# A change to a kernel

A Trainium2 kernel in raw Bass for eight cores. Each change is traced through the code before it is run; then its result is given, and at the end why.

## The inputs

From the reference program:

~~~python
D_MODEL = 1024
BATCH = 1
SEQ = 1024
DEPTH = 1
HEAD_DIM = 64
SWA_Q_HEADS = 8
SWA_KV_HEADS = 2
SWA_GROUP = SWA_Q_HEADS // SWA_KV_HEADS
WINDOW = 128
BLOCK = 128
FOX_HEADS = 8
ROPE_THETA = 10000.0
SWA_Q_W = SWA_Q_HEADS * HEAD_DIM
SWA_KV_W = SWA_KV_HEADS * HEAD_DIM
FOX_W = FOX_HEADS * HEAD_DIM
MIX_WIDTH = SWA_Q_W + FOX_W
IN_PROJ_W = SWA_Q_W + 2 * SWA_KV_W + 3 * FOX_W + FOX_HEADS
PEER_HEADS = 8
PEER_N_KEYS = 128
PEER_N_EXPERTS = PEER_N_KEYS ** 2
PEER_QUERY_DIM = 256
PEER_HALF = PEER_QUERY_DIM // 2
PEER_TOPK = 16
PEER_CHUNK = 128
PLE_DIM = 256
RMS_EPS = 1e-6
kernel_name = "hymba_swa_fox_peer_layer"
_drawn_inputs = setup_inputs
def setup_inputs(seed: int = 0) -> dict:
    key = jax.random.key(seed)
    ks = jax.random.split(key, 20)
    f32 = jnp.float32
    D = D_MODEL
    def nrm(k, shape, scale):
        return jax.random.normal(k, shape, f32) * scale
    def gain(k, shape):
        return 1.0 + 0.02 * jax.random.normal(k, shape, f32)
    return {
        "x": jax.random.normal(ks[0], (BATCH, SEQ, D), f32),
        "p": jax.random.normal(ks[1], (DEPTH, BATCH, SEQ, PLE_DIM), f32),
        "norm_mix_g": gain(ks[2], (DEPTH, D)),
        "w_in": nrm(ks[3], (DEPTH, D, IN_PROJ_W), D ** -0.5),
        "b_forget": jax.random.uniform(ks[4], (DEPTH, FOX_HEADS), f32, 1.0, 4.0),
        "sinks": nrm(ks[5], (DEPTH, SWA_Q_HEADS), 0.5),
        "g_out_a": gain(ks[6], (DEPTH, SWA_Q_W)),
        "g_out_b": gain(ks[7], (DEPTH, FOX_W)),
        "w_out": nrm(ks[8], (DEPTH, MIX_WIDTH, D), MIX_WIDTH ** -0.5),
        "norm_ffn_g": gain(ks[9], (DEPTH, D)),
        "w_query": nrm(ks[10], (DEPTH, D, PEER_HEADS * PEER_QUERY_DIM), D ** -0.5),
        "sub_keys": nrm(ks[11], (DEPTH, 2, PEER_N_KEYS, PEER_HALF), PEER_HALF ** -0.5),
        "expert_u": nrm(ks[12], (DEPTH, PEER_N_EXPERTS, D), D ** -0.5),
        "expert_v": nrm(ks[13], (DEPTH, PEER_N_EXPERTS, D), PEER_HEADS ** -0.5),
        "norm_ple_g": gain(ks[14], (DEPTH, D)),
        "w_ple_gate": nrm(ks[15], (DEPTH, D, D), D ** -0.5),
        "w_ple_proj": nrm(ks[16], (DEPTH, PLE_DIM, D), PLE_DIM ** -0.5),
        "norm_final_g": gain(ks[17], (D,)),
    }
def setup_inputs(seed=0):
    import zlib
    import numpy as np
    out = dict(_drawn_inputs(seed))
    spreads = {}
    factors = {'sinks': 7.428,
     'g_out_a': 10.719,
     'g_out_b': 11.135,
     'norm_ffn_g': 10.625,
     'norm_ple_g': 64.0,
     'norm_final_g': 8.299}
    for name, (base, spread) in spreads.items():
        noise = np.random.default_rng([zlib.crc32(name.encode()), seed]).standard_normal(out[name].shape)
        drawn = base * np.exp(spread * noise) if base else spread * noise
        out[name] = __import__('jax').numpy.asarray(drawn.astype(out[name].dtype))
    for name, factor in factors.items():
        out[name] = (out[name] * factor).astype(out[name].dtype)
    return out
~~~

## The kernel

This version passes the check below. Parts that the changes do not touch are left out, as marked.

~~~python
from contextlib import ExitStack
import numpy as np
import concourse.bass as bass
from concourse import mybir
F32 = mybir.dt.float32
F32R = mybir.dt.float32r
BF16 = mybir.dt.bfloat16
U32 = mybir.dt.uint32
ACT = mybir.ActivationFunctionType
ALU = mybir.AluOpType
AX = mybir.AxisListType
NCORES = 8
P = 128
# ... lines 14 to 16 left out
D = 1024
DC = D // P
HALF = 512
HEAD = 64
SWA_HEADS, SWA_KV, FOX_HEADS = 8, 2, 8
PAIRS = 4
# ... lines 23 to 29 left out
PEER_HEADS, KEYS, TOPK = 8, 128, 16
SEL = PEER_HEADS * TOPK
# ... lines 32 to 36 left out
def spread(ap, at, n):
    shape = list(ap.shape)
    return ap.unsqueeze(at).broadcast_to(shape[:at] + [n] + shape[at:])
def joined(ap):
    return ap.rearrange("p a b -> p (a b)")
class Tools:
    def __init__(self, nc):
        self.nc, self.held = nc, []
    def sem(self, name):
        self.held.append(self.nc.alloc_semaphore(name=name))
        return self.held[-1]
# ... lines 48 to 53 left out
    def sb(self, ctx, name, shape, dt=F32, side="left"):
        return ctx.enter_context(self.nc.sbuf_tensor(name, shape, dt, side=side))
    def ps(self, ctx, name, shape, dt=F32):
        return ctx.enter_context(self.nc.psum_tensor(name, shape, dt))
class Chain:
    def __init__(self, engine, sem):
        self.engine, self.sem, self.n = engine, sem, 0
# ... lines 61 to 64 left out
def three_passes(pe, out, lhs_hi, lhs_lo, rhs_hi, rhs_lo, first=True, last=True):
# ... lines 66 to 68 left out
class Pieces:
    VALUES, QUERIES, KEYS = range(0, DC), range(DC, 2 * DC), range(2 * DC, 2 * DC + PAIRS)
    N = KEYS.stop
    RAW, SLOTS = 5, 3
    def __init__(self, tl, first, ctx, d):
# ... lines 74 to 78 left out
        self.loaded = first.sems("piece_loaded", self.N - 1) + [tl.sem("piece_last_loaded")]
# ... lines 80 to 86 left out
        self.raw = tl.sb(self.raw_ctx, "piece_raw", [P, self.RAW, D], F32, "right")
# ... lines 88 to 109 left out
    def load(self, sp, p):
        if self.RAW <= p < self.N - 1:
            self.wait_split(sp, p - self.RAW)
        sp.dma_start(self.held(p), self.source(p)).then_inc(self.loaded[p], 16)
    def gain_keys(self, pool, p):
        pool.wait_ge(self.loaded[p], 16)
        rows = self.held(p).rearrange("p (k f) -> p k f", k=DC)
        pool.tensor_tensor(rows, rows, spread(self.gain[:], 2, P), ALU.mult).then_inc(self.gained, 1)
    def split_hi(self, act, p):
        act.wait_ge(self.loaded[p], 16)
        if p >= DC + self.SLOTS:
            act.wait_ge(self.used, p - DC - self.SLOTS + 1)
        if p in self.KEYS:
            act.wait_ge(self.gained, p - self.KEYS.start + 1)
            act.copy(self.parts(p)[0], self.held(p)).then_inc(self.hi_ready, 1)
        else:
            act.mul(self.parts(p)[0], self.held(p), self.row_gain(p)).then_inc(self.hi_ready, 1)
    def split_lo(self, engine, p):
        hi, lo = self.parts(p)
        engine.wait_ge(self.hi_ready, p + 1)
        if p in self.KEYS:
            q = engine.tensor_tensor(lo, self.held(p), hi.bitcast(F32), ALU.subtract)
        else:
            q = engine.scalar_tensor_tensor(out=lo, in0=self.held(p), scalar=self.row_gain(p), in1=hi.bitcast(F32),
                                            op0=ALU.mult, op1=ALU.subtract)
        q.then_inc(self.last_lo_ready if p == self.N - 1 else self.lo_ready, 1)
# ... lines 136 to 139 left out
def values_and_queries(nc, tl, d, const, banks, h, v, swa_k, queries, xt_hi, xt_lo, rstd, pieces):
# ... lines 141 to 147 left out
    with ExitStack() as ctx:
# ... lines 149 to 180 left out
        def _(sp):
# ... lines 182 to 208 left out
            sp.dma_start(const["ident"][:], d["ident"][:, :]).then_inc(ident_loaded, 16)
            sp.wait_ge(ident_loaded, 16)
        @block.scalar
        def _(act):
            def hi(i):
                act.wait_ge(xt_loaded[i], 16)
                act.copy(xt_hi[:, :, cols(i)], xt_in[:, i % XT]).then_inc(hi_ready, 1)
# ... lines 216 to 244 left out
            for p in range(EARLY.stop, pieces.KEYS.start + pieces.SLOTS):
                pieces.split_hi(act, p)
        @block.vector
        def _(dve):
            def lo(i):
                dve.wait_ge(hi_ready, i + 1)
                dve.tensor_tensor(xt_lo[:, :, cols(i)], xt_in[:, i % XT], xt_hi[:, :, cols(i)].bitcast(F32),
                                  ALU.subtract).then_inc(lo_ready, 1)
# ... lines 253 to 256 left out
            def keep(i):
# ... lines 258 to 261 left out
                if t >= PREV:
                    dve.tensor_scalar(v[:, t, 0:V_FOX], o[:, 0, 0:V_FOX], rstd[:, t:t + 1], None, ALU.mult)
                    dve.tensor_scalar(swa_k[:, t - PREV, :], o[:, 1, V_PART:V_PART + P], rstd[:, t:t + 1], None, ALU.mult)
                keep_fox_values(dve, v, rstd, t, joined(o)).then_inc(out_read, 1)
            def split(which):
                for p in which:
                    pieces.split_lo(dve, p)
# ... lines 269 to 285 left out
            split(range(EARLY.stop, pieces.KEYS.start))
            dve.wait_ge(pieces.used, DC)
            dve.tensor_scalar(queries[:], joined(out[Q_TURN % OUTS]), rstd[:, OWN:OWN + 1], None, ALU.mult) \
                .then_inc(out_read, 1)
            split(pieces.KEYS[:pieces.SLOTS])
            keep(NB - 2)
        @block.gpsimd
        def _(pool):
# ... lines 294 to 296 left out
            for p in pieces.KEYS[:pieces.SLOTS]:
                pieces.gain_keys(pool, p)
        @block.tensor
        def _(pe):
            def bank_free(turn):
                if turn >= OUTS:
                    pe.wait_ge(out_read, turn - OUTS + 1)
# ... lines 304 to 318 left out
            def own_queries():
                bank_free(Q_TURN)
                for k in range(DC):
                    pieces.wait_split(pe, DC + k)
                    w = pieces.parts(DC + k)
                    for n in range(2):
                        now = slice(n * HALF, (n + 1) * HALF)
                        q = three_passes(pe, out[Q_TURN % OUTS][:, n, :], xt_hi[:, k, cols(0)], xt_lo[:, k, cols(0)],
                                         w[0][:, now], w[1][:, now], k == 0, k == DC - 1)
# ... lines 328 to 338 left out
def keys_and_decay(nc, tl, ctx, d, const, banks, xt_hi, xt_lo, rstd, v, swa_k, queries, pieces, att, scratch):
# ... lines 340 to 352 left out
    z, z_neg, neg_abs, e, soft, low, log_f, after = (
        tl.sb(ctx, f"kd_{n}", [P, NB, FOX_HEADS])
        for n in ("z", "z_neg", "neg_abs", "e", "soft", "low", "log_f", "after"))
# ... lines 356 to 362 left out
    turned = banks["turned"][:].rearrange("p (a c) t -> p a c t", a=2)
# ... lines 364 to 383 left out
    turned_ready = tl.sem("kd_turned_ready")
# ... lines 385 to 392 left out
    def halves(u):
        return slice(u * HEAD, (u + 1) * HEAD)
    def heads_of(kind, part, u, half):
        if kind == SWA:
            return att["swa_q_" + part][halves(half), u * PAIRS:(u + 1) * PAIRS, :]
        return att["fox_q_" + part][halves(half), :, :].rearrange("p (c u) t -> p c u t", u=2)[:, :, u, :]
# ... lines 399 to 405 left out
    def keep_head_lo(dve, c, u):
        k = att["fox_k"][2 * c + u]
        dve.tensor_tensor(k[halves(1 - u), :], keys_f32[halves(u), :], k[halves(u), :].bitcast(F32),
                          ALU.subtract).then_inc(lo_read, 1)
    def keep_head_hi(act, c, u):
        act.copy(att["fox_k"][2 * c + u][halves(u), :], keys_f32[halves(u), :]).then_inc(hi_read, 1)
# ... lines 412 to 418 left out
    def sync(sp):
        pieces.load(sp, pieces.N - 1)
        for to, src in ((bias, d["b_forget"].partition_broadcast(P)), (later, d["later"][:, :]),
# ... lines 422 to 425 left out
            sp.dma_start(to[:], src).then_inc(small_loaded, 16)
        sp.wait_ge(filled, 3)
        sp.wait_ge(parts_ready, 1)
        for rows, n, part in ((att["key_rows"], 0, key_hi), (att["key_rows"], 1, key_lo),
                              (query_rows, 2, query_hi), (query_rows, 3, query_lo)):
            sp.dma_start(rows[n * FOX_HEADS:(n + 1) * FOX_HEADS, :].bitcast(F32), part[:].bitcast(F32)) \
                .then_inc(placed, 16)
        sp.wait_ge(placed, 64)
    def scalar(act):
# ... lines 435 to 446 left out
        act.copy(rstd_row[:, 0:HALF], turned[:, 0].rearrange("p c t -> p (c t)")).then_inc(row_ready, 1)
# ... lines 448 to 450 left out
        act.copy(token_sums[:], total[:, 0, 0:NB * FOX_HEADS]).then_inc(sums_kept, 1)
        act.wait_ge(turned_ready, 1)
        for kind in (FOX, SWA):
            for u in range(2):
                for to in range(2):
                    q = act.mul(heads_of(kind, "hi", u, to), turned[halves(u), kind, :, :], SCALE)
# ... lines 457 to 459 left out
    def gpsimd(pool):
        pool.wait_ge(rstd_split, 1)
        for part, of in ((rstd_diag_hi, rstd_hi), (rstd_diag_lo, rstd_lo)):
            pool.tensor_tensor(part[:], spread(const["ident"][:], 1, NB), spread(of[:].bitcast(F32), 2, P), ALU.mult) \
# ... lines 464 to 468 left out
        pieces.split_lo(pool, pieces.N - 1)
        pool.wait_ge(placed, 64)
        pool.wait_ge(small_loaded, 16 * N_SMALL)
        pool.tensor_tensor(att["fox_rows"][:], spread(query_rows[:].bitcast(F32), 1, FOX_HEADS),
                           spread(head_pick[:], 2, P), ALU.mult).then_inc(masked, 1)
    def vector(dve):
        chain = Chain(dve, step)
        def scale(c):
# ... lines 477 to 479 left out
            dve.tensor_tensor(keys_f32[:], joined(out[c % 2][:]), rstd_row[:], ALU.mult) \
                .then_inc(scaled_ready, 1)
        def rotate(x, heads, block_of, to):
            n = heads * HEAD
            view = x.rearrange("p (g s f) -> p g s f", g=heads, s=2)
            part = partner[:, to, 0:n].rearrange("p (g s f) -> p g s f", g=heads, s=2)
            for s in range(2):
                now = slice(s * HEAD // 2, (s + 1) * HEAD // 2)
                dve.tensor_tensor(part[:, :, s, :], view[:, :, 1 - s, :], spread(sin[:, block_of, now], 1, heads),
                                  ALU.mult)
            chain.step(dve.tensor_tensor(straight[:, to, 0:n].rearrange("p (g f) -> p g f", g=heads),
                                         x.rearrange("p (g f) -> p g f", g=heads),
                                         spread(cos[:, block_of, :], 1, heads), ALU.mult))
            dve.tensor_tensor(x, straight[:, to, 0:n], partner[:, to, 0:n], ALU.add).then_inc(rotated, 1)
        keep_fox_values(dve, v, rstd, VALUES_ORDER[-1], joined(banks["turned"][:]))
        chain.step(dve.tensor_copy(rstd_hi[:], rstd[:]))
        dve.tensor_tensor(rstd_lo[:], rstd[:], rstd_hi[:].bitcast(F32), ALU.subtract).then_inc(rstd_split, 1)
        dve.tensor_copy(att["ident16"][:], const["ident"][:])
        dve.wait_ge(small_loaded, 16 * N_SMALL)
        chain.step(dve.tensor_tensor(z[:], v[:, :, V_FORGET:V_KEEP], spread(bias[:], 1, NB), ALU.add))
        dve.tensor_scalar(low[:], z[:], 0.0, None, ALU.min)
        chain.step(dve.tensor_scalar(z_neg[:], z[:], -1.0, None, ALU.mult))
# ... lines 502 to 504 left out
        chain.step(dve.tensor_tensor(log_f[:], low[:], soft[:], ALU.subtract))
# ... lines 506 to 512 left out
        dve.tensor_copy(rstd_row[:, HALF:T], turned[:, 1].rearrange("p c t -> p (c t)")).then_inc(row_ready, 1)
# ... lines 514 to 519 left out
        dve.tensor_scalar(att["neg_sinks"][:], att["sinks"][:], -1.0, None, ALU.mult)
# ... lines 521 to 524 left out
        chain.step(dve.tensor_tensor(key_lo[:], sums[:], key_hi[:].bitcast(F32), ALU.subtract))
        own = slice(OWN * P, T)
        dve.tensor_scalar(query_hi[:], key_hi[:, own].bitcast(F32), -1.0, None, ALU.mult)
        dve.tensor_scalar(query_lo[:], key_lo[:, own].bitcast(F32), -1.0, None, ALU.mult).then_inc(parts_ready, 1)
        dve.wait_ge(turned_ready, 1)
        for kind in (FOX, SWA):
            dve.wait_ge(q_hi_ready, (FOX, SWA).index(kind) + 1)
            for u in range(2):
                for to in range(2):
                    q = dve.scalar_tensor_tensor(out=heads_of(kind, "lo", u, to), in0=turned[halves(u), kind, :, :],
                                                 scalar=SCALE, in1=heads_of(kind, "hi", u, u).bitcast(F32),
                                                 op0=ALU.mult, op1=ALU.subtract)
# ... lines 537 to 544 left out
        for g in range(2):
            q = dve.tensor_tensor(att["swa_k"][halves(1 - g), g, :], total[halves(g), 0, 0:2 * P],
                                  att["swa_k"][halves(g), g, :].bitcast(F32), ALU.subtract)
        q.then_inc(swa_k_ready, 1)
        scale(3)
    def tensor(pe):
        def keys(c):
            p = pieces.KEYS[c]
# ... lines 553 to 556 left out
            for n in range(2):
                now = slice(n * HALF, (n + 1) * HALF)
                for k in range(DC):
                    rows = slice(k * P, (k + 1) * P)
                    q = three_passes(pe, out[c % 2][:, n, :], w[0][:, rows], w[1][:, rows],
                                     xt_hi[:, k, now], xt_lo[:, k, now], k == 0, k == DC - 1)
# ... lines 563 to 566 left out
        for n in range(2):
            for part in (rstd_diag_hi, rstd_diag_lo):
                q = pe.matmul(turned[:, n].rearrange("p c t -> p (c t)"), ones[:],
                              part[:, n * NB // 2:(n + 1) * NB // 2].rearrange("p b t -> p (b t)"),
                              start=(part is rstd_diag_hi), stop=(part is rstd_diag_lo))
# ... lines 572 to 579 left out
        for c in range(2 * PAIRS):
            q = pe.transpose(turned[:, c // PAIRS, c % PAIRS, :], queries[:, c * P:(c + 1) * P], const["ident"][:])
        q.then_inc(turned_ready, 1)
        pe.wait_ge(sums_kept, 1)
        for t in range(NB):
            q = pe.transpose(total[0:FOX_HEADS, t // (NB // 2), t % (NB // 2) * P:(t % (NB // 2) + 1) * P],
                             token_sums[:, t * FOX_HEADS:(t + 1) * FOX_HEADS], const["ident"][:])
# ... lines 587 to 590 left out
        for b in range(2):
            q = pe.transpose(total[:, 0, b * P:(b + 1) * P], swa_k[:, b, :], const["ident"][:])
# ... lines 593 to 599 left out
def attention(nc, tl, ctx, const, v, att, ready, keep_last, keys_used, banks, mixed, h, w, loaded, norms, ahead):
# ... lines 601 to 613 left out
    turn = banks["turned"]
# ... lines 615 to 617 left out
    scored, max_ready, prob, turned, taken = (
        per_unit(n) for n in ("scored", "max_ready", "prob", "turned", "taken"))
# ... lines 620 to 625 left out
    masks, ident16, ident = att["masks"], att["ident16"], const["ident"]
# ... lines 627 to 630 left out
    act_t, halves = norms["act_t"], [slice(n * HALF, (n + 1) * HALF) for n in range(2)]
    product_of = (banks["wide"], banks["y"])
    OUT = 0
    def turned_at(i):
        return banks["small"][:, 0, i * P:(i + 1) * P] if i < len(EARLY) else turn[:, 2 * (i - len(EARLY)), :]
    def sync(sp):
        sp.wait_ge(*keys_used)
        for to, src, arrived in ahead:
            sp.dma_start(to, src).then_inc(arrived, 16)
        for u in (*FOX, SWA):
            sp.wait_ge(scored[u], PAIRS)
    def vector(dve):
# ... lines 643 to 659 left out
        def take_fox(u, c):
            dve.wait_ge(turned[u], c + 1)
            dve.tensor_copy(fox_turned[:, u, :, :], turn[:]).then_inc(taken[u], 1)
        def take(u, c):
# ... lines 664 to 672 left out
            dve.wait_ge(turned[u], c + 1)
            dve.tensor_copy(swa_turned[:], turn[:].rearrange("p (h b) q -> p h b q", b=4)[:, :, 0:2, :]) \
# ... lines 675 to 677 left out
        for c in range(PAIRS):
# ... lines 679 to 689 left out
            dve.tensor_tensor(mixed[:, fox_at:fox_at + 2 * HEAD].rearrange("p (h d) -> p h d", d=HEAD),
                              o[:, 0:2, :], spread(inv[:, 0:2], 2, HEAD), ALU.mult)
            swa = mixed[:, 0:SWA_HEADS * HEAD].rearrange("p (u c d) -> p u c d", u=2, d=HEAD)
            dve.tensor_tensor(swa[:, :, c, :], o[:, 2:4, :], spread(inv[:, 2:4], 2, HEAD),
                              ALU.mult).then_inc(o_read, 1)
        dve.wait_ge(loaded["row_gains"], 16)
        dve.wait_ge(mixed_turned, 2)
        for i, k in enumerate(LATE[2:]):
            q = dve.tensor_scalar(act_t[:, k, :], turned_at(len(EARLY) + 2 + i), w["row_gains"][:, OUT, k:k + 1], None,
                                  ALU.mult)
# ... lines 700 to 703 left out
        for n in range(2):
            for g in range(2):
                dve.wait_ge(norms["wide_ready"], 2 * n + g + 1)
                q = dve.scalar_tensor_tensor(out=h[:, halves[n]], in0=product_of[g][:, n, :],
                                             scalar=norms["rstd"][:, OUT, g:g + 1], in1=h[:, halves[n]],
                                             op0=ALU.mult, op1=ALU.add)
# ... lines 710 to 712 left out
            q.then_inc(norms["h_ready"], 1)
    def scalar(act):
        for c in range(PAIRS):
            for u in FOX:
                act.wait_ge(max_ready[u], c + 1)
                if c:
                    act.wait_ge(turned[u], c)
# ... lines 720 to 725 left out
            if c:
                act.wait_ge(turned[SWA], c)
# ... lines 728 to 735 left out
        act.wait_ge(loaded["row_gains"], 16)
        for part, chunks in enumerate((EARLY, LATE[:2])):
            act.wait_ge(mixed_turned, part + 1)
            for i, k in enumerate(chunks):
                q = act.mul(act_t[:, k, :], turned_at(len(EARLY) * part + i), w["row_gains"][:, OUT, k:k + 1])
            q.then_inc(act_t_ready[0], 1)
            if part == 0:
# ... lines 743 to 750 left out
    def tensor(pe):
        def score(u, c):
            if c:
                pe.wait_ge(prob[u], c)
            if u == SWA:
                for g in range(2):
                    for part in ("swa_q_hi", "swa_q_lo"):
                        pe.matmul(swa_s[:, g, :], att[part][:, g * PAIRS + c, :], att["swa_k"][:, g, :],
                                  start=(part == "swa_q_hi"), stop=False)
# ... lines 760 to 766 left out
            for n in range(2):
                now = slice(n * HALF, (n + 1) * HALF)
                out = fox_s[u][:, n, :]
                for part in ("fox_q_hi", "fox_q_lo"):
                    pe.matmul(out, att[part][:, head, :], att["fox_k"][head][:, now],
                              start=(part == "fox_q_hi"), stop=False)
# ... lines 773 to 775 left out
                q = pe.matmul(out, att["fox_rows"][:, head, :], att["key_rows"][:, now], start=False, stop=True)
            q.then_inc(scored[u], 1)
        def turn_probs(u, c):
# ... lines 779 to 783 left out
            if u == SWA:
                for g in range(2):
                    for b in range(2):
                        q = pe.transpose(turn[:, 4 * g + b, :], swa_p[:, g, b * P:(b + 1) * P], ident[:])
            else:
                for b in range(NB):
                    q = pe.transpose(turn[:, b, :], fox_p[:, u, b * P:(b + 1) * P], ident[:])
            q.then_inc(turned[u], 1)
# ... lines 792 to 806 left out
        def turn_mixed(part):
            pe.wait_ge(o_read, PAIRS - 1 + part)
            if part == 0:
                pe.wait_ge(prob[SWA], PAIRS)
            for i, k in enumerate((EARLY, LATE)[part]):
                q = pe.transpose(turned_at(len(EARLY) * part + i), mixed[:, k * P:(k + 1) * P], ident[:])
            q.then_inc(mixed_turned, 1)
        def turn_h():
            pe.wait_ge(norms["h_ready"], 1)
            for k in range(DC // 2):
                q = pe.transpose(turn[:, k, :], h[:, k * P:(k + 1) * P], ident[:])
            q.then_inc(norms["turned_ready"], 1)
        def project(k, n):
            g = k // (DC // 2)
            return pe.matmul(product_of[g][:, n, :], act_t[:, k, :], w["out"][:, k, halves[n]],
# ... lines 822 to 841 left out
        pe.wait_ge(loaded["out"], 16)
# ... lines 843 to 853 left out
        for n in range(2):
            for k in LATE:
                q = project(k, n)
                if k in (LATE[1], LATE[3]):
                    q.then_inc(norms["wide_ready"], 1)
                if (k, n) == (LATE[1], 1):
                    turn_h()
    return {"sync": sync, "vector": vector, "scalar": scalar, "tensor": tensor}
def rest(nc, tl, ctx, d, const, h, banks, norms, mixed, ple, w, loaded, stored, out_dram):
    U_RING = 8
    V_RING = PEER_HEADS
# ... lines 865 to 871 stand in the diff
    BY_TENSOR = [j for j in range(SEL) if j not in BY_VECTOR]
    WHOLE_BY_TENSOR = [j for j in WHOLE if j not in BY_VECTOR]
    ident, eps = const["ident"], const["eps"]
    square, ssq, mean, root, rstd, act_t = (norms[n] for n in ("square", "ssq", "mean", "root", "rstd", "act_t"))
    squared, rooted, rstd_ready, wide_ready, projected, h_ready, h_step = (
        norms[n] for n in ("squared", "rooted", "rstd_ready", "wide_ready", "projected", "h_ready", "h_step"))
    projected_first = norms["early"]
# ... lines 879 to 895 stand in the diff
    top_p = tl.sb(ctx, "top_p", [P, 2, TOPK], U32)
    left = tl.sb(ctx, "left", [P, 2, KEYS])
    pair_sum = tl.sb(ctx, "pair_sum", [P, TOPK, TOPK])
    pair_left = tl.sb(ctx, "pair_left", [P, TOPK * TOPK])
    neg_best = tl.sb(ctx, "neg_best", [P, PEER_HEADS])
    place = tl.sb(ctx, "place", [P, TOPK], U32)
# ... lines 902 to 906 left out
    gate_e = tl.sb(ctx, "gate_e", [P, PEER_HEADS, TOPK])
    gate_sum = tl.sb(ctx, "gate_sum", [P, PEER_HEADS])
    gate_inv = tl.sb(ctx, "gate_inv", [P, PEER_HEADS])
    gate = tl.sb(ctx, "gate", [P, SEL])
    u_rows = tl.sb(ctx, "u_rows", [P, U_RING, D])
    v_rows = w["query"][0][:].rearrange("p c k f -> p c (k f)")
    product = tl.sb(ctx, "product", [P, 2, D], BF16)
    gained = mixed
    dot = tl.sb(ctx, "dot", [P, SEL])
    gelu = tl.sb(ctx, "gelu", [P, SEL])
    coef = tl.sb(ctx, "coef", [P, SEL])
# ... lines 918 to 924 stand in the diff
    ple_out = tl.sem("ple_out")
    ple_ready = tl.sem("ple_ready")
    mean_ready = tl.sem("mean_ready")
    scaled_ready = tl.sems("scaled_ready", 2)
    turned_ready = norms["turned_ready"]
    act_t_ready = tl.sems("act_t_ready", 2)
# ... lines 931 to 944 left out
    gelu_ready = tl.sem("gelu_ready")
    coef_ready = tl.sem("coef_ready")
    diag_ready = tl.sem("diag_ready")
    summed = tl.sem("summed")
    sig_ready = tl.sem("sig_ready")
    part_ready = tl.sem("part_ready")
# ... lines 951 to 960 stand in the diff
    SCORE_AFTER[2 * PEER_HEADS - 1] = (2 * PEER_HEADS - 2, 2 * PEER_HEADS - 1)
    def sync(sp):
        sp.dma_start(w["gate"][:], d["w_ple_gate"].rearrange("(k p) d -> p k d", p=P)).then_inc(loaded["ple_gate"], 16)
        def load_query(c):
            sp.dma_start(w["query"][1][:, c], d["w_query"][PEER_HEADS + c]).then_inc(loaded["query"][2 + c // 4], 16)
        for n, c in enumerate(projected_first):
            sp.wait_ge(projected, n + 1)
            load_query(c)
        sp.wait_ge(wide_ready, 4)
        sp.dma_start(iota[:], d["iota"].partition_broadcast(P)).then_inc(iota_loaded, 16)
        for c in range(PEER_HEADS):
# ... lines 972 to 977 left out
    def gpsimd(pool):
# ... lines 979 to 983 left out
        for j in range(SEL + GROUP):
# ... lines 985 to 990 left out
            if j == GROUP:
                pool.wait_ge(q_ready, PEER_HEADS)
# ... lines 993 to 997 left out
        pool.wait_ge(experts_ready, 2 * PEER_HEADS + 1)
# ... lines 999 to 1005 left out
        for n, cols in enumerate(GATE_COLS):
            pool.wait_ge(h_ready, 4 + n + 1)
            pool.tensor_tensor(gained[:, cols], h[:, cols], w["gain_final"][:, cols], ALU.mult).then_inc(gained_ready, 1)
    def scalar(act):
        done = [2]
        def squares(norm, n, src, cols):
            if done[0] >= 2:
                act.wait_ge(squared, done[0] - 1)
            act.activation(square[:, done[0] % 2, 0:cols.stop - cols.start], src[:, cols], ACT.Square,
                           accum_out=ssq[:, norm, n:n + 1]).then_inc(squared, 1)
            done[0] += 1
        def roots(norm):
            act.wait_ge(mean_ready, norm)
            act.activation(root[:, norm, 0:1], mean[:, norm:norm + 1], ACT.Sqrt, scale=1.0 / D,
                           bias=eps[:, 0:1]).then_inc(rooted, 1)
        def take_turned(i):
            act.wait_ge(turned_ready, 2 * (i - 1) + 1)
            for k in range(DC // 2):
                act.mul(act_t[:, k, :], turned[:, k, :], w["row_gains"][:, i, k:k + 1]).then_inc(act_t_ready[0], 1)
        for n in range(2):
            act.wait_ge(h_ready, n + 1)
# ... lines 1027 to 1030 left out
        for i in range(2 * PEER_HEADS):
# ... lines 1032 to 1034 left out
            act.copy(query[:, i % 2, :], q_out[i % 2]).then_inc(query_ready, 1)
            for j in SCORE_AFTER.get(i, ()):
                act.wait_ge(rstd_ready, FFN + 1)
                act.wait_ge(s_ready, j + 1)
                act.mul(scores[:, j // 2, j % 2, :], s_out[j % 2], rstd[:, FFN, 0:1]).then_inc(scores_ready, 1)
# ... lines 1040 to 1043 left out
        def activate(g):
            at = slice(g * GROUP, (g + 1) * GROUP)
            act.wait_ge(dotted, (g + 1) * GROUP)
            act.activation(gelu[:, at], dot[:, at], ACT.Gelu).then_inc(gelu_ready, 1)
        def diagonals(g):
            act.wait_ge(coef_ready, g + 1)
            for n, j in enumerate(BY_TENSOR):
                if j // GROUP == g:
# ... lines 1052 to 1060 stand in the diff
            activate(2 * i)
            diagonals(2 * i)
# ... lines 1063 to 1080 stand in the diff
        act.activation(const["warm"][:, 3:4], eps[:], ACT.Sigmoid)
        act.wait_ge(rstd_ready, PLE_NORM + 1)
        def sigmoid(n):
            act.wait_ge(wide_ready, 4 + n + 1)
            act.activation(xn[:, GATE_COLS[n]], gate_out[n], ACT.Sigmoid,
                           scale=rstd[:, PLE_NORM, 0:1]).then_inc(sig_ready, 1)
        sigmoid(0)
        for n in range(2):
            sigmoid(n + 1)
            act.wait_ge(h_ready, 4 + n + 1)
            squares(LAST, n, h, GATE_COLS[n])
# ... lines 1092 to 1095 left out
        act.mul(scaled[:, halves[1]], gained[:, halves[1]], rstd[:, LAST, 0:1]).then_inc(scaled_ready[1], 1)
    def vector(dve):
# ... lines 1098 to 1106 left out
        def experts(i, first, bits):
            now = slice(first, first + 8)
            n = 1 << bits
            dve.tensor_scalar(digit_u[:, 0, now], place[:, now], bits, None, ALU.logical_shift_right)
            chain.step(dve.tensor_scalar(digit_u[:, 1, now], place[:, now], n - 1, None, ALU.bitwise_and))
            chain.step(dve.tensor_tensor(pick[:, :, now, 0:n], spread(digit_u[:, :, now], 3, n),
                                         spread(spread(iota[:, 0:n], 1, 8), 1, 2), ALU.is_equal))
            chain.step(dve.tensor_tensor(pick[:, :, now, 0:n], pick[:, :, now, 0:n], spread(top_p[:, :, 0:n], 2, 8),
                                         ALU.mult))
            chain.step(dve.tensor_reduce(key[:, :, now], pick[:, :, now, 0:n], AX.X, ALU.add))
            dve.scalar_tensor_tensor(out=expert[:, i * TOPK + first:i * TOPK + first + 8], in0=key[:, 0, now],
                                     scalar=float(KEYS), in1=key[:, 1, now], op0=ALU.mult,
                                     op1=ALU.add).then_inc(experts_ready, 1)
        def choose(i):
            dve.wait_ge(scores_ready, 2 * i + 2)
            s = [scores[:, i, c, :] for c in range(2)]
# ... lines 1123 to 1128 left out
            chain.step(dve.tensor_tensor(few.rearrange("p (a b) -> p a b", a=8), spread(top_v[:, 0, 0:8], 2, 8),
                                         spread(top_v[:, 1, 0:8], 1, 8), ALU.add))
# ... lines 1131 to 1142 left out
            chain.step(dve.tensor_tensor(pair_sum[:], spread(top_v[:, 0, :], 2, TOPK),
                                         spread(top_v[:, 1, :], 1, TOPK), ALU.add))
# ... lines 1145 to 1148 left out
            dve.tensor_scalar(neg_best[:, i:i + 1], best[:, i, 0:1], -1.0, None, ALU.mult).then_inc(best_ready, 1)
        def half_experts():
            dve.wait_ge(experts_ready, 2 * PEER_HEADS)
            for n in range(2):
                q = dve.tensor_scalar(expert_half[:, n, :], expert[:, SEL - TOPK:SEL], 2.0, float(n), ALU.mult, ALU.add)
            q.then_inc(experts_ready, 1)
        def gates(i):
            dve.wait_ge(gate_e_ready, i + 1)
            dve.reciprocal(gate_inv[:, i:i + 1], gate_sum[:, i:i + 1]).then_inc(gate_inv_ready, 1)
            dve.wait_ge(gate_inv_ready, i + 1)
            dve.tensor_scalar(gate[:, i * TOPK:(i + 1) * TOPK], gate_e[:, i, :], gate_inv[:, i:i + 1], None,
                              ALU.mult).then_inc(gate_ready, 1)
        def coefs(g):
            at = slice(g * GROUP, (g + 1) * GROUP)
# ... lines 1163 to 1173 stand in the diff
                              spread(w["row_gains"][:, i, DC // 2:DC], 2, P), ALU.mult).then_inc(act_t_ready[1], 1)
        take_turned(1)
        whole_norm(FFN)
        dve.wait_ge(loaded["gains"], 32)
        dve.wait_ge(h_ready, 2)
        dve.scalar_tensor_tensor(out=xn[:], in0=h[:], scalar=rstd[:, FFN, 0:1], in1=w["gain_ffn"][:],
                                 op0=ALU.mult, op1=ALU.mult).then_inc(xn_ready, 1)
# ... lines 1181 to 1183 left out
        for i in range(PEER_HEADS):
            for k in range(TOPK):
# ... lines 1186 to 1191 left out
                dve.scalar_tensor_tensor(out=product[:, j % 2, :], in0=u_rows[:, j % U_RING, :], scalar=1.0,
                                         in1=xn[:], op0=ALU.mult, op1=ALU.mult,
                                         accum_out=dot[:, j:j + 1]).then_inc(dotted, 1)
                if k == GROUP - 1:
                    if i == 0:
                        choose(1)
                    gates(i)
            if i + 2 < PEER_HEADS:
# ... lines 1200 to 1214 stand in the diff
        def add_row(j, cols):
            return dve.scalar_tensor_tensor(out=h[:, cols], in0=v_rows[:, j % V_RING, cols], scalar=coef[:, j:j + 1],
                                            in1=h[:, cols], op0=ALU.mult, op1=ALU.add)
        def add_sum(n, steps):
            dve.wait_ge(summed, steps)
            return dve.tensor_tensor(h[:, halves[n]], h[:, halves[n]], y[:, n, :], ALU.add)
        for j in BY_VECTOR:
            dve.wait_ge(v_loaded[j % V_RING], 16 * (j // V_RING + 1))
            h_chain.step(add_row(j, slice(0, D) if j in WHOLE else halves[0]))
            if j in WHOLE:
                h_chain.step(add_sum(1, len(WHOLE_BY_TENSOR)))
        for n, j in enumerate(SPLIT):
            dve.wait_ge(v_half_loaded[n], 16)
            if j < SPLIT[-1]:
                h_chain.step(add_row(j, halves[1]))
            else:
# ... lines 1231 to 1239 stand in the diff
            dve.wait_ge(sig_ready, n + 1)
            dve.tensor_tensor(ple[:, cols], ple[:, cols], xn[:, cols], ALU.mult).then_inc(part_ready, 1)
            dve.wait_ge(part_ready, n + 1)
            dve.tensor_tensor(h[:, cols], h[:, cols], ple[:, cols], ALU.add).then_inc(h_ready, 1)
        dve.wait_ge(h_ready, 4 + len(GATE_COLS))
        dve.scalar_tensor_tensor(out=product[:, 0, cols], in0=h[:, cols], scalar=1.0, in1=h[:, cols], op0=ALU.mult,
                                 op1=ALU.mult, accum_out=ssq[:, LAST, 2:3]).then_inc(last_squared, 1)
        dve.wait_ge(last_squared, 1)
        whole_norm(LAST, len(GATE_COLS))
        dve.wait_ge(gained_ready, 2)
# ... lines 1250 to 1258 stand in the diff
            for k in ks:
                q = pe.matmul(q_out[i % 2], w["query"][i // PEER_HEADS][:, i % PEER_HEADS, k, :], act_t[:, k, :],
                              start=(k == 0), stop=(k == DC - 1))
            if k == DC - 1:
                q.then_inc(q_ready, 1)
        first, second = range(DC // 2), range(DC // 2, DC)
        for k in first:
            pe.wait_ge(act_t_ready[0], k + 1)
            query_product(0, [k])
        pe.wait_ge(h_ready, 2)
        turn(1, h)
        query_product(1, first)
        pe.wait_ge(act_t_ready[1], 1)
        for i in range(2):
            query_product(i, second)
        pe.wait_ge(loaded["keys"], 16)
        for i in range(1, 2 * PEER_HEADS):
# ... lines 1276 to 1284 left out
        pe.wait_ge(loaded["ple"], 32)
# ... lines 1286 to 1288 left out
                              start=(k == 0), stop=(k == PLE // P - 1))
        q.then_inc(ple_out, 1)
        for i, j in enumerate(BY_TENSOR):
            pe.wait_ge(diag_ready, i + 1)
            pe.wait_ge(v_loaded[j % V_RING], 16 * (j // V_RING + 1))
            for n in range(2) if j in WHOLE else range(1):
# ... lines 1295 to 1328 stand in the diff
        @block.sync
        def _(sp):
            for phase in phases:
                if "sync" in phase:
                    phase["sync"](sp)
        @block.scalar
# ... lines 1335 to 1353 left out
def program(nc, d, out):
    with ExitStack() as top:
        tl = Tools(nc)
        whole = top.enter_context(ExitStack())
        const = {"ident": tl.sb(whole, "ident", [P, P]), "eps": tl.sb(whole, "eps", [P, 1]),
                 "warm": tl.sb(whole, "warm", [P, 5])}
        h = tl.sb(whole, "h", [P, D])
        loaded = {n: nc.alloc_semaphore(name=f"{n}_loaded")
                  for n in ("row_gains", "gains", "ple", "out", "keys", "ple_gate")}
        loaded["query"] = [nc.alloc_semaphore(name=f"query_loaded{n}") for n in range(4)]
        stored = nc.alloc_semaphore(name="stored")
        att_ctx = ExitStack()
        v = tl.sb(att_ctx, "v", [P, NB, V_KEEP])
        acts = ExitStack()
        xt_hi = tl.sb(acts, "xt_hi", [P, DC, T], F32R, "right")
        xt_lo = tl.sb(acts, "xt_lo", [P, DC, T], F32R, "right")
        swa_k = tl.sb(acts, "swa_k_tokens", [P, 2, P], F32, "right")
        queries = tl.sb(acts, "queries", [P, D], F32, "right")
        banks = {n: tl.ps(top, n, shape) for n, shape in (
            ("turned", [P, DC, P]), ("wide", [P, 2, HALF]), ("y", [P, 2, HALF]), ("small", [P, 2, HALF]))}
        first = Tools(nc)
        pieces = Pieces(tl, first, acts, d)
        rstd = tl.sb(att_ctx, "rstd_mix", [P, NB])
        values_and_queries(nc, first, d, const, banks, h, v, swa_k, queries, xt_hi, xt_lo, rstd, pieces)
        first.recycle()
# ... lines 1379 to 1381 left out
        scratch_ctx = ExitStack()
# ... lines 1383 to 1385 left out
        scratch_ctx.close()
        with ExitStack() as after_diag:
# ... lines 1388 to 1404 left out
        keys_ctx = ExitStack()
        keys, ready, keep_last = keys_and_decay(nc, tl, keys_ctx, d, const, banks, xt_hi, xt_lo, rstd, v, swa_k, queries,
                                                   pieces, att, scratch)
        keys_ctx.close()
        acts.close()
        late = top.enter_context(ExitStack())
        mixed = tl.sb(late, "mixed", [P, D], F32, "right")
        ple = tl.sb(late, "ple", [P, D], F32, "right")
        w = {n: tl.sb(late, n, [P, D], F32, "right") for n in ("gain_ffn", "gain_final")}
        w["row_gains"] = tl.sb(late, "row_gains", [P, 3, DC], F32, "right")
        w["ple_proj"] = tl.sb(late, "w_ple_proj", [P, PLE // P, D], F32, "right")
        w["p_t"] = tl.sb(late, "p_t", [P, PLE // P, P], F32, "right")
        w["keys"] = tl.sb(late, "sub_keys", [P, 2, KEYS], F32, "right")
        norms = {n: tl.sb(late, n, shape, dt, "right") for n, shape, dt in (
            ("act_t", [P, DC, P], F32), ("square", [P, 2, HALF], BF16), ("ssq", [P, 4, 3], F32), ("mean", [P, 4], F32),
            ("root", [P, 4, 2], F32), ("rstd", [P, 4, 2], F32))}
        query_a = tl.sb(late, "w_query", [P, PEER_HEADS, DC, P], F32, "right")
        early = ExitStack()
        query_b = tl.sb(early, "w_out_then_query", [P, PEER_HEADS, DC, P], F32, "right")
# ... lines 1424 to 1426 left out
        norms.update({n: tl.sem(n) for n in ("squared", "rooted", "rstd_ready", "wide_ready", "projected", "turned_ready",
                                             "h_ready", "h_step")})
        attend = attention(
            nc, tl, att_ctx, const, v, att, ready, keep_last, (pieces.used, DC + PAIRS), banks, mixed, h, w, loaded, norms,
            [(w["row_gains"][:], d["row_gains"][:, :, :], loaded["row_gains"]),
             (w["out"], d["w_out"].rearrange("(k p) d -> p k d", p=P), loaded["out"]),
             *((w[g][:], d[g].partition_broadcast(P), loaded["gains"]) for g in ("gain_ffn", "gain_final")),
             (w["keys"][:], d["sub_keys"].rearrange("c p k -> p c k"), loaded["keys"]),
             *((query_a[:, 4 * n:4 * n + 4], d["w_query"][4 * n:4 * n + 4].rearrange("c p k f -> p c k f"),
                loaded["query"][n]) for n in range(2)),
             (w["ple_proj"][:], d["w_ple_proj"].rearrange("(k p) d -> p k d", p=P), loaded["ple"]),
# ... lines 1438 to 1444 stand in the diff
        return np.ascontiguousarray(a)
    w_in = np.asarray(i["w_in"])[0]
    swa_k0 = SWA_HEADS * HEAD
    swa_v0 = swa_k0 + SWA_KV * HEAD
    fox_q0 = swa_v0 + SWA_KV * HEAD
    fox_k0 = fox_q0 + FOX_HEADS * HEAD
# ... lines 1451 to 1460 left out
    return {
        "norm_mix_g": contiguous(np.asarray(i["norm_mix_g"])[0].reshape(DC, P).T),
        "row_gains": contiguous(np.stack([np.concatenate([i["g_out_a"][0], i["g_out_b"][0]]), i["norm_ffn_g"][0],
# ... lines 1464 to 1467 left out
        "w_q": contiguous(w_in[:, q_cols].reshape(DC, P, D)),
# ... lines 1469 to 1479 left out
def constants():
    row = np.arange(ROWS)
    return {
        "ident": np.eye(P, dtype=np.float32),
# ... lines 1484 to 1494 left out
    before = np.where((k > q) & (core > 0), 0.0, NEG)
# ... lines 1496 to 1502 left out
def kernel(**inputs):
# ... lines 1504 to 1509 left out
    for core in range(NCORES):
        order = [(core + 1 + t) % NB for t in range(NB)]
        own = slice(core * P, (core + 1) * P)
        x = host["x"][0].reshape(NB, P, D)[order]
        maps.append({**shared, **core_constants(core),
                     "x": np.ascontiguousarray(x.reshape(T, D)),
# ... lines 1516 to 1519 left out
    out = nc.dram_tensor("out", (P, D), F32, kind="ExternalOutput").ap()
    program(nc, dram, out)
    r = _run(nc, [{f"in_{n}": a for n, a in m.items()} for m in maps], core_ids=list(range(NCORES)))
    return np.concatenate([r.results[c]["out"] for c in range(NCORES)], 0).reshape(1, T, D)
~~~

## The check

Each version is built for the chip and then run in the instruction-level simulator with its race detector on. The run must end, and the outputs must be finite and agree with the reference within bounds. A version can fail by a data race, a semaphore race, a deadlock, NaN or inf, wrong values, a read of memory that it has not written, or a refusal by the build. The simulator fills memory that was never written with NaN and refuses most reads of bytes that still belong to an earlier tile.

## Change 1, to the kernel above

~~~diff
--- before.py
+++ after.py
@@ -865,7 +865,6 @@
     GROUP = 8
     GROUPS = SEL // GROUP
     DIAGS = GROUP
-    GATE_SPLIT = {i: (2 * i - 2, 2 * i - 1) for i in range(1, 1 + DC // 2)}
     SPLIT = range(SEL - 7, SEL)
     WHOLE = range(SPLIT.start)
     BY_VECTOR = (SPLIT.start - 1, *SPLIT[1:4:2])
@@ -879,17 +878,10 @@
     turned, wide, y = (banks[n] for n in ("turned", "wide", "y"))
     scaled = tl.sb(ctx, "scaled", [P, D])
     xn = tl.sb(ctx, "xn", [P, D])
-    choosing = ExitStack()
-    scores = tl.sb(choosing, "scores", [P, PEER_HEADS, 2, KEYS])
-    choosing.close()
-    act_hi = tl.sb(ctx, "act_hi", [P, DC, P], F32R)
-    act_lo = tl.sb(ctx, "act_lo", [P, DC, P], F32R)
+    scores = tl.sb(ctx, "scores", [P, PEER_HEADS, 2, KEYS])
     diag = tl.sb(ctx, "diag", [P, DIAGS, P])
     best = tl.sb(ctx, "best", [P, PEER_HEADS, TOPK])
-    raw = ExitStack()
-    w["gate"] = tl.sb(raw, "w_gate", [P, DC, D])
-    raw.close()
-    w["gate_lo"] = tl.sb(ctx, "w_gate_lo", [P, DC, D], F32R)
+    w["gate"] = tl.sb(ctx, "w_gate", [P, DC, D])
     query = tl.sb(ctx, "query", [P, 2, P])
     iota = tl.sb(ctx, "iota", [P, TOPK])
     top_v = tl.sb(ctx, "top_v", [P, 2, TOPK])
@@ -918,7 +910,9 @@
     q_out = [x[:, 0, 0:P] for x in (wide, y)]
     s_bank = [banks["small"][:, s, :] for s in range(2)]
     s_out = [b[:, 0:KEYS] for b in s_bank]
+    turned_by_vector = s_bank[1][:, 0:2 * P].rearrange("p (k t) -> p k t", k=2)
     STAY_WARM = 8
+    FIRST, SECOND_BY_SCALAR, SECOND_BY_VECTOR = range(DC // 2), range(DC // 2, DC // 2 + 2), range(DC // 2 + 2, DC)
     GATE_COLS = [slice(0, 3 * P), slice(3 * P, 6 * P), slice(6 * P, D)]
     gate_out = [wide[:, 0, 0:3 * P], wide[:, 1, 0:3 * P], s_bank[0][:, 0:2 * P]]
     iota_loaded = tl.sem("iota_loaded")
@@ -951,10 +945,8 @@
     xn_ready = tl.sem("xn_ready")
     last_squared = tl.sem("last_squared")
     gained_ready = tl.sem("gained_ready")
-    act_hi_ready = tl.sem("act_hi_ready")
-    act_lo_ready = tl.sem("act_lo_ready")
-    gate_hi_ready = tl.sem("gate_hi_ready")
-    gate_lo_ready = tl.sem("gate_lo_ready")
+    gate_act_by_scalar = tl.sem("gate_act_by_scalar")
+    gate_act_by_vector = tl.sem("gate_act_by_vector")
     OUT, FFN, PLE_NORM, LAST = range(4)
     halves = [slice(n * HALF, (n + 1) * HALF) for n in range(2)]
     SCORE_AFTER = {1: (0, 1), **{i: (i - 1,) for i in range(3, 2 * PEER_HEADS)}}
@@ -1052,9 +1044,6 @@
                     if n >= DIAGS:
                         act.wait_ge(summed, n - DIAGS + 1)
                     act.mul(diag[:, n % DIAGS, :], ident[:], coef[:, j:j + 1]).then_inc(diag_ready, 1)
-        def gate_weights_hi(k):
-            act.wait_ge(loaded["ple_gate"], 16)
-            act.mul(w["gate_hi"][:, k, :], w["gate"][:, k, :], w["row_gains"][:, 2, k:k + 1]).then_inc(gate_hi_ready, 1)
         gate_exp(0)
         gate_exp(1)
         for i in range(PEER_HEADS):
@@ -1063,18 +1052,15 @@
             if i == 0:
                 act.wait_ge(ple_out, 1)
                 act.copy(ple[:], joined(wide[:])).then_inc(ple_ready, 1)
-            if i in GATE_SPLIT:
-                for g in GATE_SPLIT[i]:
-                    gate_weights_hi(g)
             activate(2 * i + 1)
             if i + 2 < PEER_HEADS:
                 gate_exp(i + 2)
             diagonals(2 * i + 1)
         act.activation(const["warm"][:, 2:3], eps[:], ACT.Sqrt)
         for n in range(2):
-            now = slice(n * DC // 2, (n + 1) * DC // 2)
             act.wait_ge(turned_ready, 2 + n + 1)
-            act.copy(act_hi[:, now, :], turned[:, now, :]).then_inc(act_hi_ready, 1)
+            for k in (FIRST, SECOND_BY_SCALAR)[n]:
+                act.mul(act_t[:, k, :], turned[:, k, :], w["row_gains"][:, 2, k:k + 1]).then_inc(gate_act_by_scalar, 1)
             act.wait_ge(h_ready, 2 + n + 1)
             squares(PLE_NORM, n, h, halves[n])
         roots(PLE_NORM)
@@ -1163,11 +1149,6 @@
             dve.wait_ge(gelu_ready, g + 1)
             dve.wait_ge(gate_ready, g * GROUP // TOPK + 1)
             dve.tensor_tensor(coef[:, at], gelu[:, at], gate[:, at], ALU.mult).then_inc(coef_ready, 1)
-        def gate_weights_lo(k):
-            dve.wait_ge(gate_hi_ready, k + 1)
-            dve.scalar_tensor_tensor(out=w["gate_lo"][:, k, :], in0=w["gate"][:, k, :],
-                                     scalar=w["row_gains"][:, 2, k:k + 1], in1=w["gate_hi"][:, k, :].bitcast(F32),
-                                     op0=ALU.mult, op1=ALU.subtract).then_inc(gate_lo_ready, 1)
         def take_turned(i):
             dve.wait_ge(turned_ready, 2 * (i - 1) + 2)
             dve.tensor_tensor(act_t[:, DC // 2:DC, :], turned[:, DC // 2:DC, :],
@@ -1200,15 +1181,7 @@
                 choose(i + 2)
             if i + 2 == PEER_HEADS - 1:
                 half_experts()
-            if i in GATE_SPLIT:
-                for g in GATE_SPLIT[i]:
-                    gate_weights_lo(g)
         coefs(GROUPS - 1)
-        def split_lo(n):
-            now = slice(n * DC // 2, (n + 1) * DC // 2)
-            dve.wait_ge(act_hi_ready, n + 1)
-            dve.tensor_tensor(act_lo[:, now, :], turned[:, now, :], act_hi[:, now, :].bitcast(F32),
-                              ALU.subtract).then_inc(act_lo_ready, 1)
         dve.wait_ge(coef_ready, GROUPS)
         h_chain = Chain(dve, h_step)
         h_chain.n = 2
@@ -1231,9 +1204,10 @@
                 add_row(j, halves[1]).then_inc(h_ready, 1)
             if n == 0:
                 add_sum(0, len(BY_TENSOR)).then_inc(h_ready, 1)
-            if n == 2:
-                split_lo(0)
-        split_lo(1)
+        now = slice(SECOND_BY_VECTOR.start, SECOND_BY_VECTOR.stop)
+        dve.wait_ge(turned_ready, 4)
+        dve.tensor_tensor(act_t[:, now, :], turned_by_vector, spread(w["row_gains"][:, 2, now], 2, P),
+                          ALU.mult).then_inc(gate_act_by_vector, 1)
         whole_norm(PLE_NORM)
         dve.wait_ge(ple_ready, 1)
         for n, cols in enumerate(GATE_COLS):
@@ -1250,9 +1224,10 @@
         dve.tensor_scalar(scaled[:, halves[0]], gained[:, halves[0]], rstd[:, LAST, 0:1], None, ALU.mult) \
             .then_inc(scaled_ready[0], 1)
     def tensor(pe):
-        def turn(n, src):
+        def turn(n, src, apart=()):
             for k in range(n * DC // 2, (n + 1) * DC // 2):
-                q = pe.transpose(turned[:, k, :], src[:, k * P:(k + 1) * P], ident[:])
+                to = turned_by_vector[:, k - SECOND_BY_VECTOR.start, :] if k in apart else turned[:, k, :]
+                q = pe.transpose(to, src[:, k * P:(k + 1) * P], ident[:])
             q.then_inc(turned_ready, 1)
         def query_product(i, ks):
             pe.wait_ge(loaded["query"][i // 4], 16 if i < PEER_HEADS else 64)
@@ -1295,34 +1270,27 @@
                 q = pe.matmul(y[:, n, :], diag[:, i % DIAGS, :], v_rows[:, j % V_RING, halves[n]], start=(i == 0),
                               stop=(j == (BY_TENSOR, WHOLE_BY_TENSOR)[n][-1]))
             q.then_inc(summed, 1)
-        pe.wait_ge(gate_lo_ready, DC)
+        pe.wait_ge(loaded["ple_gate"], 16)
         pe.wait_ge(ple_ready, 1)
-        def by_hi(n, ks):
-            for k in ks:
-                for part in ("gate_hi", "gate_lo"):
-                    pe.matmul(gate_out[n], act_hi[:, k, :], w[part][:, k, GATE_COLS[n]],
-                              start=(k == 0 and part == "gate_hi"), stop=False)
-        def by_lo(n, ks):
-            for k in ks:
-                q = pe.matmul(gate_out[n], act_lo[:, k, :], w["gate_hi"][:, k, GATE_COLS[n]],
-                              start=False, stop=(k == DC - 1))
-            return q
+        def gate_product(g, k):
+            return pe.matmul(gate_out[g], act_t[:, k, :], w["gate"][:, k, GATE_COLS[g]],
+                             start=(k == 0), stop=(k == DC - 1))
         pe.wait_ge(h_ready, 3)
         turn(0, h)
         for _ in range(STAY_WARM):
-            pe.matmul(gate_out[-1], w["gate_hi"][:, 0, 0:P], w["gate_hi"][:, 0, GATE_COLS[-1]], start=True, stop=True)
-        pe.wait_ge(act_hi_ready, 1)
+            pe.matmul(gate_out[-1], w["gate"][:, 0, 0:P], w["gate"][:, 0, GATE_COLS[-1]], start=True, stop=True)
+        for k in FIRST:
+            pe.wait_ge(gate_act_by_scalar, k + 1)
+            for g in range(len(GATE_COLS)):
+                gate_product(g, k)
+        pe.wait_ge(h_ready, 4)
+        turn(1, h, SECOND_BY_VECTOR)
+        pe.wait_ge(gate_act_by_scalar, len(FIRST) + len(SECOND_BY_SCALAR))
+        pe.wait_ge(gate_act_by_vector, 1)
         for g in range(len(GATE_COLS)):
-            by_hi(g, first)
-        pe.wait_ge(h_ready, 4)
-        turn(1, h)
-        pe.wait_ge(act_lo_ready, 1)
-        for g in range(len(GATE_COLS)):
-            by_lo(g, first)
-        pe.wait_ge(act_lo_ready, 2)
-        for g in range(len(GATE_COLS)):
-            by_hi(g, second)
-            by_lo(g, second).then_inc(wide_ready, 1)
+            for k in range(DC // 2, DC):
+                q = gate_product(g, k)
+            q.then_inc(wide_ready, 1)
     return {"sync": sync, "vector": vector, "scalar": scalar, "gpsimd": gpsimd, "tensor": tensor}
 def in_turn(nc, *phases):
     with nc.Block() as block:
@@ -1438,7 +1406,6 @@
              (w["p_t"][:], d["p_t"].rearrange("(k p) t -> p k t", p=P), loaded["ple"])])
         att_ctx.close()
         early.close()
-        w["gate_hi"] = tl.sb(late, "w_gate_hi", [P, DC, D], F32R, "right")
         in_turn(nc, keys, attend, rest(nc, tl, late, d, const, h, banks, norms, mixed, ple, w, loaded, stored, out))
 def layouts(i):
     def contiguous(a):
~~~

### Trace

1. The diff, hunk by hunk.
 - `GATE_SPLIT` goes.
 - `act_hi`, `act_lo` and `w["gate_lo"]` go. `scores` and `w["gate"]` become plain tensors of `ctx`.
 - `turned_by_vector` is new, a view of `s_bank[1][:, 0:2 * P]`. Ranges `FIRST` (0-3), `SECOND_BY_SCALAR` (4-5) and `SECOND_BY_VECTOR` (6-7) are new.
 - Four semaphores go; `gate_act_by_scalar` and `gate_act_by_vector` come.
 - ACT: the weight splits go; the copy to `act_hi` becomes `act.mul` into `act_t`.
 - DVE: the low splits go; one `tensor_tensor` writes `act_t[:, 6:8, :]`.
 - PE: `turn` gains `apart`; single fp32 products replace the three passes; the weight wait is on `loaded["ple_gate"]`.
 - `program`: `w["gate_hi"]` goes.

2. Space and addresses. Does a tensor of `rest` move onto bytes that attention still reads when SP issues the early `w["gate"]` load? Per partition, `scores` is 8·2·128·4 = 8192 bytes. Before, it was closed and `act_hi` plus `act_lo` (4096 + 4096) took the same 8192. Now `scores` holds them alone, so `diag`, `best` and `w["gate"]` start where they did. `w_gate` is 32768 bytes, as was `w_gate_lo` laid over it, so `query` and all later tensors keep their offsets. On the right, `w_gate_hi` (32768 bytes) was allocated last before `rest` and only disappears. SP still comes to the load after attention's waits on `scored[u]`, with the same destination. Nothing moves, and total use falls.

3. Lifetime of `w["gate"]`. It is now read to the end by PE. The old overlay was `w_gate_lo`, which is gone, and following tensors lie above it. The bytes come from the DMA that increments `loaded["ple_gate"]` by 16; PE runs `pe.wait_ge(loaded["ple_gate"], 16)` before STAY_WARM and every gate product. The full 16 means all data landed, per the Trainium skill's DMA page. No other printed reader remains.

4. Are the products the same? Before, the weights were multiplied by `row_gains[:, 2, k]` on row k·128+p. Now the transposed h is multiplied by that value: `act_t[:, k, :]` has feature k·128+p on partition p, and the gain is per partition. The sum over k and p is the same, with `rstd` still applied in `sigmoid`. The plain fp32 operands replace hi/lo parts that approximated them. Each of the three outputs gets k = 0..7 once: `start` at k 0, `stop` at k 7. Values are equal up to rounding.

5. PE order with numbers. `turned_ready` is 1 after `turn_h` and 2 after `turn(1, h)` of the query norm. At the end `turn(0, h)` gives 3 and `turn(1, h, SECOND_BY_VECTOR)` gives 4. In the second, k = 4 and 5 go to `turned`, k = 6 and 7 to `turned_by_vector[:, 0, :]` and `[:, 1, :]`. The increment is on k = 7; matmuls complete in program order, so all four are done at 4.

6. ACT loop. n = 0: wait 3, muls k = 0..3 raise `gate_act_by_scalar` to 1..4. n = 1: wait 4, muls k = 4, 5 raise it to 6. PE waits 1, 2, 3, 4, then 4 + 2 = 6. One engine increments, in FIFO order. `gate_act_by_vector` has one increment and one wait at 1. No count can be met by a different producer.

7. Does a cycle form? ACT n = 0 needs only `turn(0)`, which needs `h_ready` 3 from DVE. PE's first products need ACT n = 0. PE's `turn(1)` needs `h_ready` 4, which DVE reaches through row additions and `summed`; the removed `split_lo(0)` was a PE/ACT dependency there. DVE then waits `turned_ready` 4, whose PE predecessors need ACT n = 0 only. ACT's squares need `h_ready` 3 and 4, not the DVE multiply. `whole_norm` follows that multiply, and its inputs need no second-half gate product. The order is acyclic.

8. PSUM banks. `turned` is 4096 bytes, two banks: k 0-3 and k 4-7. `small[:, 1, :]` is another 2 KiB bank. After 4, ACT reads k 4-5 in the second bank of `turned`, while DVE reads the second bank of `small`. Had all of k 4-7 stayed in `turned`, the two would share a bank; the split avoids it. When PE writes k 4-7, ACT can still be in its squares, which read h in SBUF; its reads of k 0-3 are in the other bank and complete by the wait on 4. Meanwhile `gate_out[2]` is `small[:, 0, :]`, a bank neither reader touches.

9. Who used `small[:, 1, :]` before? `s_out[1]` was written by PE score products and read by ACT into `scores`. Those reads raise `scores_ready`, on which `choose` waits on DVE, and DVE later raises `h_ready` 4, on which PE waits before the transposes. That closes it. The same chain through `h_ready` 3 covers STAY_WARM's overwrite of `small[:, 0, 0:256]`.

10. Reuse of `act_t`. The old readers are the query products on PE, ahead of `turn(0)` in program order; `turned_ready` 3 comes after them, so ACT's writes are safe. ACT's k 4-5 overwrite bytes DVE wrote in `take_turned(1)`: DVE raised `act_t_ready[1]`, PE waited on it, and `turned_ready` 4 follows. DVE's k 6-7 wait on 4 too. PE reading k 0-3 touches other slices than later writes.

11. Accumulation flags. The first products interleave three groups: `wide` bank 0, `wide` bank 1 and `small` bank 0. `first_mm` clears bits over its own bank, per the skill's PSUM page. The intervening transposes go to `turned` and `small` bank 1, so no open group loses bits. STAY_WARM ends before `gate_product(2, 0)` restarts that bank. `ple_ready` is still waited on before `wide` is overwritten.

12. Operands. `act_t[:, 6:8, :]`, the PSUM view and `spread(w["row_gains"][:, 2, now], 2, P)` are all [128, 2, 128] fp32; one PSUM input. The matmul outputs are 384, 384 and 256 fp32 columns, each within a bank; both operands are F32. `row_gains` was waited on by ACT and DVE in `attention`.

13. End of chain. Each g raises `wide_ready` once, 5, 6, 7, as `sigmoid` waits `4 + n + 1`. DVE changes h only after `sig_ready`, behind all transposes and both of ACT's squares. h's first half gets no write after `h_ready` 3 while PE turns it: remaining split rows touch `halves[1]`.

14. Weighing: no fault was met. The riskiest new access is the concurrent read of the second-half transposes by ACT and DVE; the separate bank behind `turned_by_vector`, with `dve.wait_ge(turned_ready, 4)`, closes it. A clean run is the forecast.

Verdict before the run: it passes the check (chance of passing: 94 in 100).

### Result

The version passed the check. It also gave the right result on a Trainium2 chip.

## Why change 1 passed

A near version failed with a data race:

~~~text
RaceCondition: Single-core race (core 0)
WRITE(w_gate) without proper synchronization with prior op READ(v) which is PE instruction #869, but this WRITE is only synchronized with PE instructions through #860. The current op is SDMA packets on HWDGE queue of SP (qSPDynamicHW) engines 0,1,2,3,4,5,6,7,8,9,10,11,12,13,14,15 (#59 on engine 0).
Prior Instruction I-4208 :  PE Matmult wait:S[at_taken_swa]>=3 out=[dt.float32@small_set+640:[[1024, 128], [1, 64]]] in=[dt.float32@v_set+3888:[[5184, 128], [1, 64]], dt.float32@rstd_row_set+512:[[1024, 128], [1, 128]]] start_tensor_calc=True stop_tensor_calc=False tile_size=(128, 128) tile_position=(0, 0) 
[cut]
~~~

From that version to this one:

~~~diff
--- before.py
+++ after.py
@@ -879,7 +879,5 @@
     scaled = tl.sb(ctx, "scaled", [P, D])
     xn = tl.sb(ctx, "xn", [P, D])
-    choosing = ExitStack()
-    scores = tl.sb(choosing, "scores", [P, PEER_HEADS, 2, KEYS])
-    choosing.close()
+    scores = tl.sb(ctx, "scores", [P, PEER_HEADS, 2, KEYS])
     diag = tl.sb(ctx, "diag", [P, DIAGS, P])
     best = tl.sb(ctx, "best", [P, PEER_HEADS, TOPK])
@@ -913,4 +911,5 @@
     s_bank = [banks["small"][:, s, :] for s in range(2)]
     s_out = [b[:, 0:KEYS] for b in s_bank]
+    turned_by_vector = s_bank[1][:, 0:2 * P].rearrange("p (k t) -> p k t", k=2)
     STAY_WARM = 8
     FIRST, SECOND_BY_SCALAR, SECOND_BY_VECTOR = range(DC // 2), range(DC // 2, DC // 2 + 2), range(DC // 2 + 2, DC)
@@ -1208,5 +1207,5 @@
         now = slice(SECOND_BY_VECTOR.start, SECOND_BY_VECTOR.stop)
         dve.wait_ge(turned_ready, 4)
-        dve.tensor_tensor(act_t[:, now, :], turned[:, now, :], spread(w["row_gains"][:, 2, now], 2, P),
+        dve.tensor_tensor(act_t[:, now, :], turned_by_vector, spread(w["row_gains"][:, 2, now], 2, P),
                           ALU.mult).then_inc(gate_act_by_vector, 1)
         whole_norm(PLE_NORM)
@@ -1226,7 +1225,8 @@
             .then_inc(scaled_ready[0], 1)
     def tensor(pe):
-        def turn(n, src):
+        def turn(n, src, apart=()):
             for k in range(n * DC // 2, (n + 1) * DC // 2):
-                q = pe.transpose(turned[:, k, :], src[:, k * P:(k + 1) * P], ident[:])
+                to = turned_by_vector[:, k - SECOND_BY_VECTOR.start, :] if k in apart else turned[:, k, :]
+                q = pe.transpose(to, src[:, k * P:(k + 1) * P], ident[:])
             q.then_inc(turned_ready, 1)
         def query_product(i, ks):
@@ -1285,5 +1285,5 @@
                 gate_product(g, k)
         pe.wait_ge(h_ready, 4)
-        turn(1, h)
+        turn(1, h, SECOND_BY_VECTOR)
         pe.wait_ge(gate_act_by_scalar, len(FIRST) + len(SECOND_BY_SCALAR))
         pe.wait_ge(gate_act_by_vector, 1)
~~~

The easiest place to break was the address of `w_gate`. SP issues its load once attention's scores are done, while PE still multiplies probabilities by `v`. The `scored[u]` waits do not cover those reads, so the load is safe only if its bytes miss `v`. That rule comes from the code and the message.

With `scores` in `ctx`, the left side holds `scaled` 4096, `xn` 4096, `scores` 8192, `diag` 4096 and `best` 512 bytes per partition before `w["gate"]`: 20992. The message gives `v` a row of 5184 fp32 values, 20736 bytes. Both stacks follow `h` in the printed lines, so `w_gate` clears `v` by 256 bytes. The old kernel had the same offset, through `act_hi` and `act_lo` of 4096 each.

The near version opened and closed `choosing` around `scores`, with those two tensors gone. `w_gate` then began 12800 bytes up, inside `v`. The run reports exactly that: the SDMA write of `w_gate` is ordered behind PE only through #860, and PE #869 reads `v`. There `scores` also shared bytes with `diag`, `best` and, from its byte 4608 to 8192, the start of `w_gate`; the printed message does not report that sharing.

The trace in hindsight. The forecast was right. Step 2 decided it: "Now `scores` holds them alone, so `diag`, `best` and `w["gate"]` start where they did". It compared offsets with the old kernel and did not name `v` or the 256-byte margin. Step 8 rightly separated the ACT and DVE reads by bank. The pass settles, for the simulator, the address question of step 2, the cycle of step 7 and the tolerance of step 4's rounding; the chip run gave the right result as well. Some steps lean on left-out lines: step 2 takes the unprinted allocations as unchanged, step 7 relies on the body of `whole_norm`, and step 9 on the score products on PE.

To carry over. When a change removes stack-allocated tensors or closes their context early, add up the new offset of each buffer that a DMA fills early, and compare it with tensors of the previous phase that the DMA's waits do not cover.
